# A change to a kernel

A Trainium2 kernel in raw Bass. Each change is traced through the code before it is run; then its result is given, and at the end why.

## The inputs

From the reference program:

~~~python
D_MODEL = 1024
BATCH = 1
SEQ = 512
DEPTH = 2
DEC_BATCH = 8
DEC_SEQ = 8
PAST_LEN = 256
PAGE_SIZE = 128
N_A = DEPTH // 2
N_B = DEPTH - N_A
CONV_W = 31
N_HEADS = 16
N_KV = 4
GROUP = N_HEADS // N_KV
HEAD_DIM = D_MODEL // N_HEADS
KV_W = N_KV * HEAD_DIM
Q_W = N_HEADS * HEAD_DIM
L_CMP = 32
STRIDE = 16
CMP_R = L_CMP // STRIDE
CMP_HID = 2 * HEAD_DIM
L_SEL = 64
TOP_N = 16
WINDOW = 512
Q_BLK = 128
D_FF = (8 * D_MODEL + 3 * 256 - 1) // (3 * 256) * 256
N_MOD = 6 * DEPTH + 4
EPS = 1e-6
FORCE = 1e3
NEG = -1e30
kernel_name = 'yoco_conformer_nsa_decoder_step'
~~~

The reference program's inputs, by name, type and shape:

~~~text
x_prompt: float32 [1, 512, 1024]
x_sample: float32 [8, 8, 1024]
cache_kv: float32 [20, 128, 4, 4, 64]
page_table: int32 [8, 2]
state_win: float32 [8, 256, 2, 4, 64]
state_conv: float32 [1, 8, 30, 1024]
c_prompt: float32 [1, 1024]
c_sample: float32 [8, 1024]
w_ada: float32 [1024, 16384]
b_ada: float32 [16384]
norm_g: float32 [2, 2, 1024]
conv_w_pw1: float32 [1, 1024, 2048]
conv_b_pw1: float32 [1, 2048]
conv_w_dw: float32 [1, 31, 1024]
conv_b_dw: float32 [1, 1024]
conv_ln_g: float32 [1, 1024]
conv_ln_b: float32 [1, 1024]
conv_w_pw2: float32 [1, 1024, 1024]
ffn_w_up: float32 [2, 1024, 5632]
ffn_w_down: float32 [2, 2816, 1024]
kv_norm_g: float32 [1024]
w_kv: float32 [1024, 1536]
w_cmp1: float32 [2, 32, 64, 128]
w_cmp2: float32 [2, 128, 64]
pe_cmp: float32 [2, 32, 64]
nsa_w_in: float32 [1, 1024, 1072]
nsa_w_o: float32 [1, 1024, 1024]
final_norm_g: float32 [1024]
~~~

## The kernel

This version passes the check below. Parts that the changes do not touch are left out, as marked.

~~~python
from contextlib import ExitStack
import concourse.bass as bass
from concourse import mybir
F32 = mybir.dt.float32
F32R = mybir.dt.float32r
I32 = mybir.dt.int32
ACT = mybir.ActivationFunctionType
ALU = mybir.AluOpType
AX = mybir.AxisListType
P = 128
D = 1024
DC = D // P
TP = 512
NB, NT = 8, 8
TS = NB * NT
T = TP + TS
HT = T // 2
CW = 31
# ... lines 19 to 30 left out
NKS = PAST + TS
# ... lines 32 to 38 left out
UNITS = []
for _j in range(DC):
    UNITS += [("pw1", 0, DC, _j * P, P), ("pw1", 0, DC, D + _j * P, P)]
U_PW2 = len(UNITS)
# ... lines 43 to 64 left out
STEPS = (CW + 3) // 4
# ... lines 66 to 79 left out
assert len(STRIP_PLAN) == U_PW2
# ... lines 81 to 91 left out
def _back(n):
    steps = len(_blocks(n))
    out = []
    for x_ in range(0, steps, 2):
        out += [("turn", n, y) for y in range(x_, min(x_ + 2, steps))]
        if x_:
            out += [("prod", n, x_ - 2), ("prod", n, x_ - 1)]
    return out + [("prod", n, steps - 1)]
def _attention_plan():
    plan, items = [], []
    def put(m):
        plan.append(m)
        if m[0] == "s_prod" or m[0] == "prod" and m[2] == len(_blocks(m[1])) - 1:
            items.append(("sample" if m[0] == "s_prod" else "prompt", m[1]))
            plan.append(("out", len(items) - 1, 0))
    for j in range(len(PROMPTS) + 1):
        more = j < len(PROMPTS)
        new = [("score", j, a) for a in range(4)] + [("cmp", j, 0)] if more else []
        old = _back(j - 1) if j else [("s_gates", 0, 0), ("p_gates", 0, 0)] + [("vc", h, 0) for h in range(4)]
        seq = new[:1]
        for k in range(1, len(new)):
            seq += old[:1] + new[k:k + 1]
            old = old[1:]
        smp = []
        for b in range(NB):
            if SMP_BACK[b] == j:
                smp += [("s_turn", b, 0), ("s_turn", b, 1), ("s_prod", b, 0), ("s_oturn", b, 0)]
        for b in range(NB):
            if SMP_FRONT[b] == j:
                smp += [("s_keys", b, 0), ("s_keys", b, 1), ("s_score", b, 0), ("s_weigh", b, 0)]
        rest, n_old, n_smp = [], 0, 0
        while n_old < len(old) or n_smp < len(smp):
            if n_smp < len(smp) and (n_smp * max(len(old), 1) < n_old * len(smp) or n_old == len(old)):
                rest.append(smp[n_smp])
                n_smp += 1
            else:
                rest.append(old[n_old])
                n_old += 1
        if more:
            rest.insert(4, ("weigh", j, 0))
        for m in seq + rest:
            put(m)
    return plan, items
ATT, ITEMS = _attention_plan()
SLOT = {m: k for k, m in enumerate(m for m in ATT if m[0] in ("score", "cmp", "s_score"))}
TURN = {m: k for k, m in enumerate(m for m in ATT if m[0] in
                                   ("turn", "s_turn", "s_oturn", "s_keys", "s_gates", "p_gates", "vc"))}
PROD = {m: k for k, m in enumerate(m for m in ATT if m[0] == "prod")}
ORD = {it: k for k, it in enumerate(ITEMS)}
assert TURN[("s_gates", 0, 0)] % 2 == 0 and TURN[("p_gates", 0, 0)] % 2 == 1
def freed(m):
    same = [k for k in TURN if k[0] == "turn" and TURN[k] < TURN[m] and TURN[k] % 4 == TURN[m] % 4]
# ... lines 144 to 150 stand in the diff
    ctx = ExitStack()
    with ctx:
        sems = {}
        def S(name):
            if name not in sems:
                sems[name] = ctx.enter_context(nc.semaphore(name))
            return sems[name]
        base = [(nc.sbuf_base + 31) // 32 * 32]
        def at(name, shape, off, dt=F32):
            return nc.alloc_sbuf_tensor_at(name, shape, dt, offset=off)
        def place(name, shape, dt=F32):
            n = 4
            for s in shape[1:]:
                n *= s
            off = base[0]
            base[0] += (n + 31) // 32 * 32
            return at(name, shape, off, dt)
        def region(nbytes):
            off = base[0]
            base[0] += (nbytes + 31) // 32 * 32
            return off
        x = place("x", [P, DC, T])
        rH = region(2 * DC * T * 4)
        Hh = at("Hh", [P, DC, T], rH, F32R)
        Hl = at("Hl", [P, DC, T], rH + DC * T * 4, F32R)
        sqb = at("sqb", [P, DC, T], rH)
        xf = at("xf", [P, DC, T], rH)
        xrows = at("xrows", [P, 3, D], rH + DC * T * 4)
        rF = region(2 * FHC * T * 4)
        ah = at("ah", [P, FHC, T], rF, F32R)
        al = at("al", [P, FHC, T], rF + FHC * T * 4, F32R)
        u_p = at("u_p", [P, DC, CW - 1 + TP], rF)
        u_s = at("u_s", [P, DC, CW - 1 + NT, NB], rF + DC * (CW - 1 + TP) * 4)
        y = at("y", [P, DC, T], rF + (DC * (CW - 1 + TP) + DC * NB * (CW - 1 + NT)) * 4)
        assert DC * (CW - 1 + TP) + DC * NB * (CW - 1 + NT) + DC * T <= 2 * FHC * T
        us4 = at("us4", [P, 4, (CW - 1 + NT) * NB], rF + (DC * (CW - 1 + TP) + DC * NB * (CW - 1 + NT) + DC * T) * 4)
        assert (DC * (CW - 1 + TP) + DC * NB * (CW - 1 + NT) + DC * T + 4 * NB * (CW - 1 + NT)) <= 2 * FHC * T
        up4 = at("up4", [P, 4, TP + 4 * STEPS], rH + DC * T * 4)
        rows0 = at("rows0", [P, 5, P], rF + DC * (CW - 1 + TP) * 4 + DC * NB * (CW - 1 + NT) * 4)
        srows = at("srows", [P, 2, D], rF + (DC * (CW - 1 + TP) + DC * NB * (CW - 1 + NT) + 3 * T) * 4)
        kvT = at("kvT", [P, 12, T], rF)
        qT = at("qT", [P, DC, T], rF + 12 * T * 4)
        Oh = at("Oh", [P, DC, T], rF + 12 * T * 4, F32R)
        Ol = at("Ol", [P, DC, T], rF + 4 * T * 4, F32R)
        off = rF + 20 * T * 4
# ... lines 196 to 243 left out
        oTs = at("oTs", [P, DC, TS], rR2)
# ... lines 245 to 247 left out
        rS = region(DC * TS * 4)
        ada_rows = [at(f"adarow{i}", [P, 4, P], (rMu, rS)[i]) for i in range(2)]
        fs = at("fs", [P, DC, TS], rS)
        qs = at("qs", [P, 2, NB, G, NT], rS)
        rG = region(2 * D * 4)
        stage = at("stage", [P, 2, D], rG)
# ... lines 254 to 259 left out
        wdT = place("wdT", [P, CW * DC])
# ... lines 261 to 268 left out
        epst = place("epst", [P, 1])
        scrap = place("scrap", [P, 1])
# ... lines 271 to 274 left out
        rtmp = place("rtmp", [P, 2, TS])
# ... lines 276 to 282 left out
        ps = ctx.enter_context(nc.psum_tensor("ps", [P, 8, 512], F32))
# ... lines 284 to 292 left out
        def end_unit(g):
            return [U_PW2, U_FFN[0] + F_UNITS + 2 * FHC, U_WO, U_FFN[1] + F_UNITS + 2 * FHC][g] + DC - 2
# ... lines 295 to 300 left out
        def smp_cols(t_):
            return t_[:, 1, HT - TS:HT].rearrange("p (b t) -> p b t", b=NB)
# ... lines 303 to 305 left out
        tile_done, tile_free = S("tile_done"), S("tile_free")
# ... lines 307 to 325 left out
        xi_rows = [P, P, P, P, TS, 120, 120]
        def rows_in(bk):
# ... lines 328 to 330 left out
            return stage[0:n, k, :] if k < 2 else xrows[0:n, k - 2, :]
# ... lines 332 to 337 left out
        CMP_MID = {3: [("turn", 0)], 4: [("turn", 2)], 5: [("hidden", 0)], 6: [("turn", 4)], 7: [("turn", 6)],
                   8: [("hidden", 1)]}
        CMP_END = {2: [("bias", 0)], 3: [("turn", 1)], 4: [("turn", 3)], 5: [("keys", 0)], 6: [("turn", 5)],
                   7: [("turn", 7)], 8: [("keys", 1)], 9: [("pairs", 0)], 11: [("prompt", 0)]}
# ... lines 342 to 352 left out
        def _(sp):
# ... lines 354 to 379 left out
            for u in range(2, U_PW2):
                if u < U_PW2 - 1:
# ... lines 382 to 384 left out
            assert u_next == U_PW2 + RING
# ... lines 386 to 424 left out
        def _(pool):
# ... lines 426 to 440 left out
            nc.gpsimd.memset(epst[:], EPS).then_inc(S("const"), 1)
            nc.gpsimd.memset(cpad[:], 0.0).then_inc(S("const"), 1)
            nc.gpsimd.memset(u_p[:, :, 0:CW - 1], 0.0).then_inc(S("const"), 1)
# ... lines 444 to 446 left out
            nc.gpsimd.memset(us4[96:P, :, (CW - 4 + NT) * NB:], 0.0).then_inc(S("wd4"), 1)
# ... lines 448 to 457 left out
            pool.wait_ge(tile_done, U_PW2)
            nc.gpsimd.memset(up4[96:P, :, TP + 4 * STEPS - 8:], 0.0).then_inc(S("up4_pad"), 1)
            pool.wait_ge(S("cr_ev"), 2)
            pool.dma_start(o["conv_prompt"][0, 0], stage[0:CW - 1, 0, :]).then_inc(S("cr_out"), 16)
            for t in range(NT):
                pool.dma_start(o["conv_sample"][0, :, CW - 1 - NT + t, :], stage[NB * t:NB * t + NB, 1, :]).then_inc(S("cr_out"), 16)
            pool.wait_ge(tile_done, U_PW2 + 1)
# ... lines 465 to 480 left out
            for b in range(NB):
                if b == 2:
                    for n in range(1 + NB):
                        pool.wait_ge(tile_done, U_FFN[0] + 6 * (n + 1))
                        if n == 0:
                            pool.dma_start(o["conv_sample"][0, :, 0:CW - 1 - NT, :],
                                           a["state_conv"][0, :, NT:CW - 1, :]).then_inc(S("thru"), 16)
# ... lines 488 to 503 left out
            pool.wait_ge(tile_free, U_KV + 10)
            for par in range(2):
                pool.dma_start(Ksw[64 * par:64 * par + 64], kvT[64 - 64 * par:128 - 64 * par, 0:4, 0:TP]).then_inc(S("ksw_in"), 16)
            for tb in range(5):
                pool.wait_ge(S("rt_ev"), 5 * tb + 3)
                if tb < 4:
                    pool.dma_start(kvp[tb], stage[:, tb % 2, :]).then_inc(S(f"kv_out{tb % 2}"), 16)
                    pool.wait_ge(S("rt_ev"), 5 * tb + 5)
                    pool.dma_start(wps[tb], winst[:, tb % 2, :]).then_inc(S(f"kv_out{tb % 2}"), 16)
                else:
                    pool.dma_start(kvs, stage[0:TS, 0, :]).then_inc(S("kv_out0"), 16)
# ... lines 515 to 523 left out
            for what, n, _x in ATT:
# ... lines 525 to 536 left out
            for tb in range(5):
                n = P if tb < 4 else TS
# ... lines 539 to 542 left out
                pool.dma_start(dst, stage[0:n, tb % 2, :]).then_inc(S(f"y_out{tb % 2}"), 16)
# ... lines 544 to 547 left out
        def _(act):
            A = nc.scalar.activation
            def split_hi(u, ub=None):
# ... lines 551 to 561 left out
                A(wh[:, u % RING, 0:K, 0:w], raw[:, u % RING, 0:K, 0:w], ACT.Copy).then_inc(hi_ready, 1)
            def strip_out(s_, turned):
                if s_ is not None:
# ... lines 565 to 567 left out
                    A(row_of(s_), strip_bank(s_), ACT.Copy).then_inc(ada_row, 1)
# ... lines 569 to 573 left out
            def root0():
                A(scrap[:], epst[:], ACT.Sqrt).then_inc(S("st_tb"), 1)
                act.wait_ge(S("st_c0"), 2)
                A(halves(r[:]), stats0, ACT.Sqrt, scale=1.0 / D, bias=epst[:]).then_inc(S("st_rms"), 1)
# ... lines 578 to 589 left out
            def root_half(g, h):
                act.wait_ge(S("st_ck"), 2 * g + h + 1)
                A(half(r, h), statsh(h), ACT.Sqrt, scale=1.0 / D, bias=epst[:]).then_inc(S("st_rms"), 1)
# ... lines 593 to 599 left out
            def end_stage(g):
                u = end_unit(g)
                act.wait_ge(S("st_tb"), g + 1)
                A(scrap[:], epst[:], ACT.Sqrt).then_inc(S("st_tb"), 1)
# ... lines 604 to 618 left out
                if g == 3:
                    for tb in range(2):
                        act.wait_ge(S("f_pe"), tb + 1)
                        A(stage[:, tb].rearrange("p (b f) -> p b f", b=2), ps[:, 2 * tb:2 * tb + 2, :], ACT.Copy).then_inc(S("fe_act"), 1)
                else:
                    act.wait_ge(S("n_s"), 3 * g + 3)
                    A(Hh[:, :, TP:T], fs[:], ACT.Copy).then_inc(S("n_hi"), 1)
                for cc in range(DC):
                    hi_half(g, 1, cc)
            def norm3_hi():
# ... lines 629 to 631 left out
                A(Hh[:, :, TP:T], fs[:], ACT.Copy).then_inc(S("n3_hi"), 1)
# ... lines 633 to 654 left out
            A(cpad[:, :, 0:1 + NB], ps[:, 6, 0:72].rearrange("p (b k) -> p k b", k=DC), ACT.Copy).then_inc(S("vec_act"), 1)
            def block_out(bk, at_=1):
# ... lines 657 to 661 left out
                else:
                    dst = u_s[:, 4 * at_:4 * at_ + 4, 0:CW - 1, 4 * (bk - 5):4 * (bk - 4)].rearrange("p c t b -> p c b t")
                    src = src.rearrange("p c (b t) -> p c b t", b=4)
                A(dst, src, ACT.Copy).then_inc(S("xi_act"), 1)
# ... lines 666 to 684 left out
            def norm0_smp(q):
                act.wait_ge(S("n0_s"), 3 * q + 3)
                A(Hh[:, 4 * q:4 * q + 4, TP:T], fs[:, 4 * q:4 * q + 4], ACT.Copy).then_inc(S("n0_hi"), 1)
# ... lines 688 to 703 left out
            def sample_rows(j):
# ... lines 705 to 707 left out
                act.wait_ge(tile_free, 2 * (j + 1))
                if j:
                    act.wait_ge(S("cs_pe"), j)
                for g in range(4):
                    for sh in range(4):
                        n = (CW - 1 + NT - sh) * NB
                        A(us4[32 * sh:32 * sh + 32, g, 0:n], u_s[32 * g:32 * g + 32, j, sh:, :].rearrange("p t b -> p (t b)"),
                          ACT.Copy).then_inc(S("us4_in"), 1)
            def sample_out(j):
                act.wait_ge(S("cs_pe"), j + 1)
                A(y[:, j, TP:T].rearrange("p (b t) -> p t b", b=NB), ps[:, conv_bank(j), 2 * P:2 * P + TS].rearrange("p (t b) -> p t b", b=NB),
                  ACT.Identity, bias=vT[:, R_BDW + j:R_BDW + j + 1]).then_inc(S("cs_ev"), 1)
            s_ = STRIPS_FIRST
            for j in range(DC):
                for k in range(2):
                    u = 2 * j + k
                    if STRIP_PLAN[u] > 1:
                        strip_out(s_, s_ - 1)
                        s_ += 1
                    if k == 1:
                        act.wait_ge(tile_done, u + 1)
                        if j >= 2:
                            act.wait_ge(tile_free, 2 * (j - 1))
                        else:
                            act.wait_ge(S("n0_lo"), 10)
                        A(halves(t2[:, j % 2, :]), tile(u), ACT.Sigmoid,
                          bias=vT[:, R_B1 + DC + j:R_B1 + DC + j + 1]).then_inc(S("sig"), 1)
                    if u == 1:
                        split_hi(3)
                        strip_out(s_, None)
                        for h in range(2):
                            block_out(6, h)
                        s_ += 1
                    if u:
                        split_hi(u + SPLIT_AHEAD)
                    if u in CONV_AT:
                        sample_out(CONV_AT[u])
                    if STRIP_PLAN[u]:
                        strip_out(s_, s_ - 1)
                        s_ += 1
                    if u in ROWS_AT:
                        sample_rows(ROWS_AT[u])
            act.wait_ge(S("up4_pad"), 1)
            act.wait_ge(tile_free, U_PW2)
            for g in range(4):
                for sh in range(4):
                    n = min(TP + 4 * STEPS - 4, CW - 1 + TP - sh)
                    A(up4[32 * sh:32 * sh + 32, g, 0:n], u_p[32 * g:32 * g + 32, DC - 1, sh:sh + n], ACT.Copy).then_inc(S("up4_in"), 1)
                if g == 1:
                    sample_out(DC - 2)
            strip_out(s_, s_ - 1)
            s_ += STRIPS_TAIL
# ... lines 760 to 772 stand in the diff
                    A(half(sqb[:, cc], h), half(y[:, cc], h), ACT.Square).then_inc(S("ln_sq"), 1)
            def ln_root(h):
                act.wait_ge(S("ln_ss"), h + 1)
                A(half(r, h), ps[:, 4 + h, 0:HT], ACT.Sqrt, scale=1.0 / D, bias=epst[:]).then_inc(S("ln_rms"), 1)
            def ln_hi(h):
                for cc in range(DC):
                    act.wait_ge(S("ln_t"), DC * h + cc + 1)
                    A(half(y[:, cc], h), half(t2[:, cc % 2], h), ACT.Silu, scale=vT[:, R_LNG + cc:R_LNG + cc + 1],
# ... lines 781 to 787 stand in the diff
            ln_squares(0, 0, DC)
            ln_squares(1, 0, 4)
# ... lines 790 to 795 stand in the diff
                split_hi(U_PW2 + m + SPLIT_AHEAD)
                square(0, m)
            def ffn(layer):
                act.wait_ge(S("n_lo"), 17 * (1 if layer == 0 else 3))
                for hf in range(2):
                    u0 = U_FFN[layer] + hf * F_UNITS
                    q0 = (2 * layer + hf) * FHC
                    for p in range(FHC):
                        ua, q = u0 + 2 * p, q0 + p
                        t = t2[:, q % 2, :]
                        act.wait_ge(tile_done, ua + 1)
                        split_hi(ua + SPLIT_AHEAD)
                        if q >= 2:
                            act.wait_ge(S("ff_lo"), q - 1)
                        A(halves(t), tile(ua), ACT.Silu).then_inc(S("ff_silu"), 1)
                        split_hi(ua + 1 + SPLIT_AHEAD)
                        act.wait_ge(tile_free, ua + 2)
                        A(ah[:, p, :], t, ACT.Copy).then_inc(S("ff_hi"), 1)
                        if layer == 0 and hf == 0 and 0 <= p - FFN_PAIR <= STRIPS_FFN:
                            n = N_STRIP - STRIPS_FFN + p - FFN_PAIR
                            strip_out(n if n < N_STRIP else None, n - 1 if p > FFN_PAIR else None)
                            for k in range(2 * n + RING_ADA, min(2 * n + RING_ADA + 2, 2 * N_STRIP)):
                                load_ada(act, k)
                    for m in range(DC - 2 if hf else DC):
                        split_hi(u0 + 2 * FHC + m + SPLIT_AHEAD)
                        if hf:
                            square(1 + 2 * layer, m)
            end_stage(0)
            ffn(0)
            end_stage(1)
            def cmp_turn(b):
                act.wait_ge(S("ct_pe"), b + 1)
                if b == 4:
                    act.wait_ge(S("hs_pe"), 2)
                A(CPv[:, :, b % 4].rearrange("p f h n -> p h n f"),
                  ps[:, 7, :].rearrange("p (h n f) -> p h n f", h=NKV, f=8), ACT.Copy).then_inc(S("cp_act"), 1)
            def cmp_hidden(g2):
                n = 4 * NKV * NCS
                for t in range(2):
                    act.wait_ge(S("hs_pe"), 2 * g2 + t + 1)
                    if t == 0 and g2 == 1:
                        act.wait_ge(S("kc_pe"), 1)
                    dst = t2[:, 1, 0:n] if t == 0 else hv_s[:, g2 * n:(g2 + 1) * n]
                    A(dst, ps[:, 6 + t, 0:n], ACT.Silu, bias=peb[:, t:t + 1]).then_inc(S("hc"), 1)
            def cmp_bias():
                act.wait_ge(S("hp_pe"), 1)
                A(peb[:], ps[:, 6, 0:2], ACT.Copy).then_inc(S("hc"), 1)
# ... lines 843 to 846 left out
            def compress(steps):
                for what, arg in steps:
                    if what == "bias":
                        cmp_bias()
                    elif what == "turn":
# ... lines 852 to 860 left out
            def rows_out(k):
                tb, g3 = k // 3, k % 3
                n = P if tb < 4 else TS
# ... lines 864 to 869 left out
                dst = stage[0:n, tb % 2, 512 * g3:512 * g3 + 512] if g3 < 2 else winst[0:n, tb % 2, :]
                A(dst, src, ACT.Copy).then_inc(S("rt_ev"), 1)
                if g3:
                    A(vrow[0:n, tb, g3 - 1].rearrange("p h d -> p (h d)"), src[:, 256:512], ACT.Copy).then_inc(S("rt_ev"), 1)
# ... lines 874 to 884 left out
            act.wait_ge(tile_free, u + 1)
# ... lines 886 to 894 left out
            def evacuate(m):
# ... lines 896 to 899 left out
                if what == "turn":
# ... lines 901 to 903 left out
                    A(PT[j % 4][0:K], src[0:K], ACT.Copy).then_inc(S("pt_act"), 1)
                elif what == "p_gates":
                    A(gates[:].rearrange("p i h r -> p i (h r)"),
                      src[:, 0:4 * 48].rearrange("p (i f) -> p i f", i=4), ACT.Copy).then_inc(S("pt_act"), 1)
                elif what == "vc":
                    A(vc_s[:, 2 * n:2 * n + 2].rearrange("p b h d -> p (b h d)"), src[0:NCS], ACT.Copy).then_inc(S("pt_act"), 1)
                elif what == "s_keys":
                    if n:
                        act.wait_ge(S("sc_pe"), SLOT[("s_score", n - 1, 0)] + 1)
                    A(KT[:, x_], src.rearrange("p (a e q) -> p a e q", a=2, e=2), ACT.Copy).then_inc(S("pt_act"), 1)
                elif what == "s_turn":
                    if n:
                        act.wait_ge(S("s_pv"), n)
                    A(PTs[:, 3 * x_:3 * x_ + 2].rearrange("p a q -> p (a q)"), src[:, 0:256], ACT.Copy).then_inc(S("s_pta"), 1)
                    if x_ == 0:
                        A(PTs[0:NCS, 6], src[0:NCS, 384:512], ACT.Copy).then_inc(S("s_pta"), 1)
                    A(PTs[0:TS, 3 * x_ + 2], src[0:TS, 256:384], ACT.Copy).then_inc(S("pt_act"), 1)
                elif what == "s_oturn":
                    q = src[0:HD, 0:P].rearrange("p (c r t) -> p c r t", c=DC, r=2)
                    A(oTs[0:HD, :, NT * n:NT * n + NT], q[:, :, 0], ACT.Copy).then_inc(S("o_smp"), 1)
                    A(oTs[HD:P, :, NT * n:NT * n + NT], q[:, :, 1], ACT.Copy).then_inc(S("pt_act"), 1)
            for at_, m in enumerate(ATT):
# ... lines 926 to 942 left out
                elif what == "out" and ITEMS[n][0] == "prompt":
                    q = ITEMS[n][1]
                    kv, i = KVI(q)
                    act.wait_ge(S("pv"), PROD[("prod", q, len(_blocks(q)) - 1)] + 1)
                    A(Oh[:, 2 * kv:2 * kv + 2, P * i:P * i + P],
                      ps[:, 6 + n % 2, 0:2 * P].rearrange("p (g q) -> p g q", g=2), ACT.Copy).then_inc(S("o_hi"), 1)
                elif m in TURN and TURN[m] % 2:
                    evacuate(m)
                if at_ == SPLIT_WO:
                    smp_done(act)
                    A(Oh[:, :, TP:T], oTs[:], ACT.Copy).then_inc(S("os_hi"), 1)
                if at_ in WO_AT:
                    split_hi(U_WO + WO_AT[at_])
# ... lines 956 to 961 left out
            for tb in range(2, 5):
                n = P if tb < 4 else TS
                act.wait_ge(S("f_pe"), tb + 1)
                act.wait_ge(S(f"y_out{tb % 2}"), 16 * (tb // 2))
                A(stage[0:n, tb % 2, 512:1024], ps[0:n, 2 * (tb % 3) + 1, :], ACT.Copy).then_inc(S("fe_act"), 1)
        @block.vector
        def _(dve):
# ... lines 969 to 1004 left out
            def residual_hi(g, m):
# ... lines 1006 to 1009 left out
                V.tensor_tensor(rtmp[:, m % 2, :].rearrange("p (b t) -> p b t", b=NB),
                                t[:, 1, HT - TS:HT].rearrange("p (b t) -> p b t", b=NB),
                                mods[:, gt, 1:].unsqueeze(2).to_broadcast([P, NB, NT]), ALU.mult).then_inc(S("r_s"), 1)
                V.scalar_tensor_tensor(x[:, m, HT:TP], t[:, 1, 0:TP - HT], mods[:, gt, 0:1], x[:, m, HT:TP],
                                       ALU.mult, ALU.add).then_inc(tile_free, 1)
                dve.wait_ge(S("r_s"), DC * rs + m + 1)
                V.tensor_tensor(x[:, m, TP:T], x[:, m, TP:T], rtmp[:, m % 2, :], ALU.add).then_inc(x_upd, 1)
            def end_stage(g):
# ... lines 1018 to 1067 left out
                V.tensor_tensor(f3, f3, r[:, TP:T].unsqueeze(1).to_broadcast([P, DC, TS]), ALU.mult).then_inc(S("n_s"), 1)
# ... lines 1069 to 1079 left out
            def norm3():
# ... lines 1081 to 1086 left out
                V.tensor_tensor(fs[:], fs[:], r[:, TP:T].unsqueeze(1).to_broadcast([P, DC, TS]), ALU.mult).then_inc(S("n3_s"), 1)
# ... lines 1088 to 1104 left out
            def residual(rs, m, u):
# ... lines 1106 to 1109 left out
                V.tensor_tensor(rtmp[:, m % 2, :].rearrange("p (b t) -> p b t", b=NB),
                                t[:, 1, HT - TS:HT].rearrange("p (b t) -> p b t", b=NB),
# ... lines 1112 to 1114 left out
                V.scalar_tensor_tensor(x[:, m, HT:TP], t[:, 1, 0:TP - HT], mods[:, g, 0:1], x[:, m, HT:TP],
                                       ALU.mult, ALU.add).then_inc(tile_free, 1)
# ... lines 1117 to 1141 left out
            for g in range(4):
                for sh in range(4):
                    V.tensor_copy(wd4[32 * sh:32 * sh + 32, g, 0:(CW - sh + 3) // 4, :],
                                  wd_k[32 * g:32 * g + 32, sh:CW:4, :]).then_inc(S("vec_dve"), 1)
# ... lines 1146 to 1153 left out
            def norm0(q):
# ... lines 1155 to 1166 left out
                V.tensor_tensor(fs[:, c4, :], fs[:, c4, :], r[:, TP:T].unsqueeze(1).to_broadcast([P, 4, TS]), ALU.mult).then_inc(S("n0_s"), 1)
# ... lines 1168 to 1188 left out
            split_lo(2)
            dve.wait_ge(S("const"), 4)
            taps = S("conv")
            odd_sum = r[:, 0:TP]
            def glu(j):
                ua = 2 * j
                if j:
                    split_lo(ua + SPLIT_AHEAD)
                dve.wait_ge(S("sig"), j + 1)
                ta, sg, b1 = tile(ua), t2[:, j % 2, :], vT[:, R_B1 + j:R_B1 + j + 1]
                n0 = CW - 1
                V.scalar_tensor_tensor(u_p[:, j, n0:n0 + HT], ta[:, 0, :], b1, sg[:, 0:HT], ALU.add, ALU.mult).then_inc(S("glu_p"), 1)
                V.scalar_tensor_tensor(u_p[:, j, n0 + HT:n0 + TP], ta[:, 1, 0:TP - HT], b1, sg[:, HT:TP],
                                       ALU.add, ALU.mult).then_inc(S("glu_p"), 1)
                V.scalar_tensor_tensor(u_s[:, j, n0:, :].rearrange("p t b -> p b t"), ta[:, 1, TP - HT:HT].rearrange("p (b t) -> p b t", b=NB), b1,
                                       sg[:, TP:T].rearrange("p (b t) -> p b t", b=NB), ALU.add, ALU.mult).then_inc(tile_free, 2)
                split_lo(ua + SPLIT_AHEAD if j == 0 else ua + 1 + SPLIT_AHEAD)
            def tap_tiles(j):
                dve.wait_ge(S("cs_pe"), j - 1)
                V.tensor_tensor(taps4[:, j % 2], sel32[:].unsqueeze(1).unsqueeze(1).to_broadcast([P, 4, STEPS, 32]),
                                wd4[:, :, :, j:j + 1].to_broadcast([P, 4, STEPS, 32]), ALU.mult).then_inc(S("taps_dve"), 1)
            per = 4
            for j in range(DC - 1):
                glu(j)
                if j == 3:
                    dve.wait_ge(S("xi_pe"), 7)
                dve.wait_ge(S("glu_p"), 2 * (j + 1))
                n0 = (CW + 1) * j
                acc, wj = [y[:, j, 0:TP], odd_sum], [wdT[:, k * DC + j:k * DC + j + 1] for k in range(3)]
                V.tensor_scalar(acc[0], u_p[:, j, 0:TP], wj[0], vT[:, R_BDW + j:R_BDW + j + 1],
                                ALU.mult, ALU.add).then_inc(taps, 1)
                if j == 0:
                    dve.wait_ge(S("n0_lo"), 10)
                else:
                    dve.wait_ge(taps, n0)
                V.tensor_scalar(acc[1], u_p[:, j, 1:1 + TP], wj[1], None, ALU.mult).then_inc(taps, 1)
                dve.wait_ge(taps, n0 + 1)
                V.scalar_tensor_tensor(acc[0], u_p[:, j, 2:2 + TP], wj[2], acc[0], ALU.mult, ALU.add).then_inc(taps, 1)
                if j == 0:
                    split_lo(2 * j + 1 + SPLIT_AHEAD)
                def tap_loop(k0, k1):
                    with dve.Fori(0, (k1 - k0) // per) as i:
                        for k in range(k0, k0 + per):
                            dve.wait_ge(taps, i * per + (n0 + k - 1))
                            V.scalar_tensor_tensor(acc[k % 2], u_p[:, j, bass.ds(i * per + k, TP)],
# ... lines 1234 to 1243 stand in the diff
                V.tensor_tensor(acc[0], acc[0], acc[1], ALU.add).then_inc(taps, 1)
                if 1 <= j < DC - 2:
                    tap_tiles(j + 1)
            dve.wait_ge(S("cs_pe"), DC - 1)
            dve.wait_ge(tile_free, U_PW2)
            for g in range(4):
                for sh in range(4):
                    n = (CW - 1 + NT - sh) * NB
                    V.tensor_copy(us4[32 * sh:32 * sh + 32, g, 0:n],
                                  u_s[32 * g:32 * g + 32, DC - 1, sh:, :].rearrange("p t b -> p (t b)")).then_inc(S("us4_dve"), 1)
            dve.wait_ge(S("cs_ev"), DC)
            dve.wait_ge(taps, (CW + 1) * (DC - 1))
            dve.wait_ge(S("pc_ev"), 1)
            for h in range(2):
                dve.wait_ge(S("ln_mu"), h + 1)
                for cc in range(DC):
                    V.tensor_tensor(half(y[:, cc], h), half(y[:, cc], h), half(mu, h), ALU.subtract).then_inc(S("ln_yc"), 1)
            def ln_t(h, cc):
                if cc >= 2:
                    dve.wait_ge(S("ln_s"), DC * h + cc - 1)
                V.tensor_tensor(half(t2[:, cc % 2], h), half(y[:, cc], h), half(r, h), ALU.mult).then_inc(S("ln_t"), 1)
            for h in range(2):
                dve.wait_ge(S("ln_rms"), h + 1)
                V.reciprocal(half(r, h), half(r, h)).then_inc(S("ln_r"), 1)
                dve.wait_ge(S("ln_r"), h + 1)
                dve.wait_ge(S("ln_yc"), 2 * DC)
                ln_t(h, 0)
                ln_t(h, 1)
                for cc in range(DC):
                    if cc + 2 < DC:
                        ln_t(h, cc + 2)
                    dve.wait_ge(S("ln_hi"), DC * h + cc + 1)
                    V.tensor_tensor(half(Hl[:, cc], h), half(y[:, cc], h), half(Hh[:, cc], h).bitcast(F32), ALU.subtract).then_inc(S("ln_lo"), 1)
            dve.wait_ge(ada_ev, 8 * 3)
            for m in range(DC - 2):
                residual(0, m, U_PW2 + m)
                split_lo(U_PW2 + m + SPLIT_AHEAD)
                add_square(0, m)
            def ffn(layer):
                for hf in range(2):
                    u0 = U_FFN[layer] + hf * F_UNITS
                    q0 = (2 * layer + hf) * FHC
                    for p in range(FHC):
                        q = q0 + p
                        split_lo(u0 + 2 * p + SPLIT_AHEAD)
# ... lines 1289 to 1291 left out
                        V.tensor_tensor(t, tile(u0 + 2 * p + 1), t, ALU.mult).then_inc(tile_free, 2)
# ... lines 1293 to 1332 left out
            def compress(steps):
                for what, arg in steps:
                    if what == "turn":
# ... lines 1336 to 1340 left out
            for f in range(12):
# ... lines 1342 to 1344 left out
                V.tensor_copy(halves(kvT[:, KV_SLOT[f], :]), tile(u)).then_inc(tile_free, 1)
                split_lo(u + SPLIT_AHEAD)
                if f == 9:
                    dve.wait_ge(tile_free, u + 1)
                compress(CMP_END.get(f, []))
            dve.wait_ge(tile_free, U_IN)
            norm3()
            cmp_prompt_out()
            for t in range(DC):
# ... lines 1354 to 1356 left out
                for par in range(2):
                    V.tensor_scalar(qs[64 * (kv % 2):64 * (kv % 2) + 64, kv // 2, :, 2 * (t % 2) + par, :],
                                    smp_cols(tile(u)[64 * par:64 * par + 64]), -SCALE, None,
                                    ALU.mult).then_inc(S("q_dve") if par == 0 else tile_free, 1)
# ... lines 1361 to 1364 left out
            dve.wait_ge(tile_free, u)
            V.tensor_copy(halves(t2[0:3 * NH, 0, :]), tile(u, 3 * NH)).then_inc(tile_free, 1)
            dve.wait_ge(tile_free, u + 1)
            def scores(n, a):
# ... lines 1369 to 1372 left out
                if n >= 2 and a == 0:
                    dve.wait_ge(S("pt_pe"), TURN[("turn", n - 2, len(_blocks(n - 2)) - 1)] + 1)
# ... lines 1375 to 1412 left out
            def s_scores(b):
                k = SLOT[("s_score", b, 0)]
                bank, nm = 2 * (k % 2), nminS[:, b % 2, :]
# ... lines 1416 to 1421 left out
                V.tensor_tensor_reduce(out=Ps[:, b % 2, 0, :], in0=ps[:, bank, 0:NKS], in1=tabs[:, b, :],
                                       scale=1.0, scalar=3.0e38, op0=ALU.add, op1=ALU.min,
                                       accum_out=nm[:, 1:2]).then_inc(S("s_z"), 1)
                V.tensor_tensor(z, ps[:, bank, NKS:NKS + NCS], tabc[:], ALU.add).then_inc(S("s_z"), 1)
                V.tensor_tensor_reduce(out=Ps[:, b % 2, 1, :], in0=ps[:, bank + 1, 0:NKS], in1=tabs[:, b, :],
# ... lines 1427 to 1440 left out
            def evacuate(m):
# ... lines 1442 to 1445 left out
                if what == "turn":
# ... lines 1447 to 1450 left out
                elif what == "s_gates":
                    tm = t2[:, 1, 0:3 * TS].rearrange("p (f t) -> p f t", t=NT)
                    V.tensor_tensor(tm, src[:, 0:3 * TS].rearrange("p (f t) -> p f t", t=NT),
# ... lines 1454 to 1462 left out
                elif what == "s_turn":
# ... lines 1464 to 1468 left out
                    V.tensor_copy(PTs[0:TS, 3 * x_ + 2], src[0:TS, 256:384]).then_inc(S("pt_dve"), 1)
# ... lines 1470 to 1476 left out
            for at_, m in enumerate(ATT):
# ... lines 1478 to 1488 left out
                elif what == "out":
                    kind, q = ITEMS[n]
# ... lines 1491 to 1506 left out
                if at_ in WO_AT:
                    split_lo(U_WO + WO_AT[at_])
# ... lines 1509 to 1516 left out
            for tb in range(2, 5):
                n = P if tb < 4 else TS
                dve.wait_ge(S("f_pe"), tb + 1)
                dve.wait_ge(S(f"y_out{tb % 2}"), 16 * (tb // 2))
                V.tensor_copy(stage[0:n, tb % 2, 0:512], ps[0:n, 2 * (tb % 3), :]).then_inc(S("fe_dve"), 1)
        @block.tensor
        def _(pe):
# ... lines 1524 to 1526 left out
            def dense(u, hi, lo, ready=None, tiles=1, midway=None, ahead=None):
                K, w = UNITS[u][2], UNITS[u][4]
                pe.wait_ge(lo_ready, u + tiles)
                if u + tiles > RING:
                    pe.wait_ge(tile_free, u + tiles - RING)
# ... lines 1532 to 1563 left out
            def turn_strip(s_):
                pe.wait_ge(ada_row, s_ + 1)
                if convs:
                    pe.wait_ge(S("cs_ev"), convs)
# ... lines 1568 to 1570 left out
            def sum_chunk(src, cc, done, n=DC, bank=6):
                for h in range(2):
                    last = M(ps[:, bank + h, 0:HT], ones[:], src[:, h * HT:(h + 1) * HT], start=(cc == 0), stop=(cc == n - 1))
                last.then_inc(done, 1)
# ... lines 1575 to 1585 left out
            def last_pair(g, hi, lo):
                u0 = end_unit(g)
                K = UNITS[u0][2]
                for h in range(2):
                    for u in (u0, u0 + 1):
                        if h == 0:
                            pe.wait_ge(lo_ready, u + 1)
                            pe.wait_ge(tile_free, u + 1 - RING)
# ... lines 1594 to 1598 left out
            def first_three(g):
                u0 = end_unit(g) + 2
                pe.wait_ge(lo_ready, u0 + 2)
                pe.wait_ge(tile_free, u0 + 2 - RING)
# ... lines 1603 to 1609 left out
                pe.wait_ge(tile_free, u0 + 3 - RING)
# ... lines 1611 to 1657 left out
            sum_chunk(sqb[:, 0, :], 0, S("st_c0"), DC - 3, bank=4)
# ... lines 1659 to 1661 left out
            sum_chunk(sqb[:, 4, :], 4, S("st_c0"), DC - 3, bank=4)
            turn_strip(1)
            strip_half(2, 0)
            strip_half(2, 1)
            turn_strip(2)
            strip_half(3, 0)
            pe.wait_ge(S("st_rms"), 1)
            pe.wait_ge(S("xi_dve"), 5)
            pe.wait_ge(S("xi_act"), 5)
            def normed0(cc):
                pe.wait_ge(S("n0_lo"), cc + 2 + cc // 4)
            def first_strips(k):
                if k == 1:
                    strip_half(3, 1)
                    turn_strip(3)
                elif k == 4:
                    block_in(5)
                elif k == 6:
                    strip_half(4, 0)
            s_ = STRIPS_FIRST + STRIPS_AHEAD
            def next_strip():
                nonlocal s_
                strip(s_)
                turn_strip(s_ - 1)
                s_ += 1
            def sample_conv(j):
                pe.wait_ge(S("taps_in") if j < 2 else S("taps_dve"), j + 1 if j < 2 else j - 1)
                pe.wait_ge(S("us4_in") if j < DC - 1 else S("us4_dve"), 16 * (j + 1) if j < DC - 1 else 16)
                for i in range(STEPS):
                    for g in range(4):
                        last = M(ps[32 * g:32 * g + 32, conv_bank(j), 2 * P:2 * P + TS], taps4[:, j % 2, g, i, :],
                                 us4[:, g, 4 * i * NB:(4 * i + NT) * NB], start=(i == 0), stop=(i == STEPS - 1))
                last.then_inc(S("cs_pe"), 1)
            dense(0, Hh, Hl, normed0, tiles=2, ahead=first_strips)
            strip_half(4, 1)
            block_in(6)
            pe.wait_ge(S("xi_act"), 9)
            for u in range(2, U_PW2):
                dense(u, Hh, Hl, midway=next_strip if STRIP_PLAN[u] > 1 else None)
                if u in CONV_AT:
                    pe.wait_ge(ada_ev, 4 * (s_ - 1))
                    sample_conv(CONV_AT[u])
                    convs += 1
                if STRIP_PLAN[u]:
                    next_strip()
# ... lines 1707 to 1726 stand in the diff
            turn_strip(s_ - 1)
            pe.wait_ge(ada_ev, 4 * s_)
            for i in range(STEPS):
                for g in range(4):
                    last = M(ps[32 * g:32 * g + 32, 7, 0:TP], taps4[:, (DC - 1) % 2, g, i, :], up4[:, g, 4 * i:4 * i + TP],
                             start=(i == 0), stop=(i == STEPS - 1))
            last.then_inc(S("pc_pe"), 1)
            sample_conv(DC - 1)
            convs += 1
            sum_y(DC - 2)
            pe.wait_ge(S("cs_ev"), DC)
            pe.wait_ge(S("pc_ev"), 1)
            sum_chunk(y[:, DC - 1, :], DC - 1, S("ln_pe"), bank=4)
            for h in range(2):
                pe.wait_ge(S("ln_mu"), 2)
                for cc in range(DC):
                    pe.wait_ge(S("ln_sq"), DC * h + cc + 1)
                    last = M(ps[:, 4 + h, 0:HT], ones[:], half(sqb[:, cc], h), start=(cc == 0), stop=(cc == DC - 1))
                last.then_inc(S("ln_ss"), 1)
            pe.wait_ge(S("cr_ev"), 2)
            def first_pw2():
                u0 = U_PW2
                pe.wait_ge(lo_ready, u0 + 2)
                for h in range(2):
                    for k in range(DC):
                        pe.wait_ge(S("ln_lo"), DC * h + k + 1)
                        for u in (u0, u0 + 1):
                            last = block_of(u, k, h, Hh, Hl, DC)
                            if h == 1 and k == DC - 1:
                                last.then_inc(tile_done, 1)
                    pe.wait_ge(lo_ready, u0 + 3)
                    for k in range(DC):
                        last = block_of(u0 + 2, k, h, Hh, Hl, DC)
                last.then_inc(tile_done, 1)
            def updated(u0, hi, lo, g, ready, tiles, begin=None):
                if begin:
                    begin()
                else:
                    dense(u0, hi, lo, ready, tiles=tiles)
                for m in range(DC if g is None else DC - 2):
                    if m >= tiles:
                        dense(u0 + m, hi, lo)
                if g is not None:
                    last_pair(g, hi, lo)
            updated(U_PW2, Hh, Hl, 0, None, RING, first_pw2)
# ... lines 1772 to 1844 left out
            def compress(steps):
                for what, arg in steps:
                    if what == "bias":
                        cmp_bias()
                    elif what == "turn":
# ... lines 1850 to 1860 left out
            def rows(k):
                tb, g3 = k // 3, k % 3
                n = P if tb < 4 else TS
# ... lines 1864 to 1902 left out
            def turn(m):
# ... lines 1904 to 1909 left out
                bank = free_turn(m)
                K = P if br < 2 else NCP
                for g in range(G):
                    src = Pp[:, n % 2, 2 * g + br, kb * P:(kb + 1) * P] if br < 2 else Pc[:, n % 2, g, :]
                    last = tr(ps[0:K, bank, g * P:(g + 1) * P], src)
                last.then_inc(S("pt_pe"), 1)
            def product(n, x_):
# ... lines 1917 to 1922 left out
                turned(pe, ("turn", n, x_))
                v = vrow[:, kb, br, kv, :] if br < 2 else vc_p[0:NCP, kv, :]
                K = P if br < 2 else NCP
                for par in range(2):
                    last = M(ps[64 * par:64 * par + 64, 6 + it % 2, 0:2 * P], v,
                             PT[TURN[("turn", n, x_)] % 4][0:K].rearrange("p (g q) -> p g q", g=G)[:, par::2, :],
                             start=(x_ == 0), stop=(x_ == len(steps) - 1))
                last.then_inc(S("pv"), 1)
            def s_keys(m):
                _w, b, br = m
                bank = free_turn(m)
                pe.wait_ge(S(f"s_in{b % 3}"), 48 * (b // 3 + 1))
                rows_ = (Cs, Cw)[br]
                for kp in range(2):
                    for par in range(2):
                        q = (2 * kp + par) * P
                        last = tr(ps[:, bank, q:q + P], rows_[b % 3][:, par, kp * P:(kp + 1) * P])
                last.then_inc(S("pt_pe"), 1)
            def s_scores(b):
                k = SLOT[("s_score", b, 0)]
                bank = 2 * (k % 2)
# ... lines 1944 to 1948 left out
                for br in range(2):
                    for kv in range(NKV):
                        b64, o32 = 64 * (kv % 2), 32 * kv
                        M(ps[o32:o32 + 32, bank + br, 0:PAST], q[kv],
                          KT[b64:b64 + 64, br, kv // 2].rearrange("p e q -> p (e q)"), start=True, stop=True)
                    for kv in range(NKV):
                        b64, o32 = 64 * (kv % 2), 32 * kv
                        M(ps[o32:o32 + 32, bank + br, PAST:NKS], q[kv], kvT[b64:b64 + 64, 2 * br + kv // 2, TP:T],
                          start=True, stop=True)
                for kv in range(NKV):
                    b64, o32 = 64 * (kv % 2), 32 * kv
                    last = M(ps[o32:o32 + 32, bank, NKS:NKS + NCS], q[kv], kcT_s[b64:b64 + 64, kv // 2, b, :],
                             start=True, stop=True)
                last.then_inc(S("sc_pe"), 1)
            def s_turn(m):
# ... lines 1964 to 1967 left out
                bank = free_turn(m)
                for kb in range(3):
                    K = P if kb < 2 else TS
                    last = tr(ps[0:K, bank, kb * P:(kb + 1) * P], Ps[:, b % 2, br, kb * P:kb * P + K])
                if br == 0:
                    last = tr(ps[0:NCS, bank, 384:512], Pcs[:, b % 2, 0:NCS])
                last.then_inc(S("pt_pe"), 1)
            def s_product(b):
# ... lines 1976 to 1983 left out
                for x_ in range(7):
                    for kv in range(NKV):
# ... lines 1986 to 1988 left out
                        elif x_ % 3 == 2:
                            lhs, rhs = PTs[0:TS, x_, o32], vrow[0:TS, 4, x_ // 3, kv, :]
# ... lines 1991 to 1994 left out
            def s_out_turn(m):
                b = m[1]
                pe.wait_ge(S("o_free"), ORD[("sample", b)] + 1)
                bank = free_turn(m)
                tr(ps[0:HD, bank, 0:P], So[:]).then_inc(S("pt_pe"), 1)
            pe.wait_ge(tile_free, U_WO)
# ... lines 2001 to 2003 left out
            for m in ATT:
# ... lines 2005 to 2009 left out
                elif what == "turn":
                    turn(m)
                elif what == "prod":
# ... lines 2013 to 2023 left out
                elif what == "s_gates":
                    bank = free_turn(m)
                    pe.wait_ge(S("q_act"), DC + 1)
                    pe.wait_ge(S("expd_in"), 16)
                    for br in range(3):
                        last = M(ps[:, bank, TS * br:TS * br + TS], expd[:, br, :], t2[0:3 * NH, 0, TP:T], start=True, stop=True)
                    last.then_inc(S("pt_pe"), 1)
                elif what == "p_gates":
                    bank = free_turn(m)
                    for i in range(4):
                        last = tr(ps[:, bank, 48 * i:48 * i + 48], t2[0:3 * NH, 0, P * i:P * i + P])
                    last.then_inc(S("pt_pe"), 1)
                elif what == "vc":
                    bank = free_turn(m)
# ... lines 2038 to 2040 left out
                    for e_ in range(2):
                        for h in range(NKV):
                            q = NCS * (NKV * (2 * n + e_) + h)
                            last = M(ps[0:NCS, bank, e_ * 256 + HD * h:e_ * 256 + HD * h + HD],
# ... lines 2045 to 2047 left out
            pe.wait_ge(S("o_free"), len(ITEMS))
            updated(U_WO, Oh, Ol, 2, None, RING)
            ffn(1)
            def turn_final(tb, cc):
                n = P if tb < 4 else TS
                return tr(ps[0:n, 2 * (tb % 3) + cc // 4, (cc % 4) * P:(cc % 4 + 1) * P], xf[:, cc, tb * P:tb * P + n])
            stat_half(3, 1)
            pe.wait_ge(tile_free, NU)
# ... lines 2056 to 2121 left out
~~~

## The check

Each version is built for the chip and then run in the instruction-level simulator with its race detector on. The run must end, and the outputs must be finite and agree with the reference within bounds. A version can fail by a data race, a semaphore race, a deadlock, NaN or inf, wrong values, a read of memory that it has not written, or a refusal by the build. The simulator fills memory that was never written with NaN and refuses most reads of bytes that still belong to an earlier tile.

## Change 1, to the kernel above

~~~diff
--- before.py
+++ after.py
@@ -144,7 +144,7 @@
     return PROD[("prod",) + same[-1][1:]] + 1 if same else 0
 SPLIT_WO = ATT.index(("s_oturn", NB - 1, 0))
 N_LAST = len(PROMPTS) - 1
-WO_AT = {ATT.index(("prod", N_LAST, 0)): 0, ATT.index(("prod", N_LAST, 1)): 1, ATT.index(("out", len(ITEMS) - 1, 0)): 2}
+WO_AT = {ATT.index(("turn", N_LAST, 1)): 0, ATT.index(("prod", N_LAST, 0)): 1, ATT.index(("out", len(ITEMS) - 1, 0)): 2}
 assert min(WO_AT) > SPLIT_WO
 KV_SLOT = {4: 0, 5: 1, 8: 2, 9: 3, 0: 4, 1: 5, 2: 6, 3: 7, 6: 8, 7: 9, 10: 10, 11: 11}
 def build(nc, a, o, c):
@@ -760,13 +760,11 @@
             strip_out(None, s_ - 1)
             for n in range(2 * s_ + 1, 2 * s_ + RING_ADA):
                 load_ada(act, n)
+            A(scrap[:], epst[:], ACT.Sqrt).then_inc(S("ln_tb"), 1)
             act.wait_ge(S("pc_pe"), 1)
             A(y[:, DC - 1, 0:TP], ps[:, 7, 0:TP], ACT.Identity,
               bias=vT[:, R_BDW + DC - 1:R_BDW + DC]).then_inc(S("pc_ev"), 1)
             sample_out(DC - 1)
-            act.wait_ge(S("cr_pe"), 1)
-            A(stage[0:CW - 1, 0, :].rearrange("p (b f) -> p b f", b=2), ps[0:CW - 1, 0:2, :], ACT.Copy).then_inc(S("cr_ev"), 1)
-            A(stage[0:TS, 1, :].rearrange("p (b f) -> p b f", b=2), ps[0:TS, 2:4, :], ACT.Copy).then_inc(S("cr_ev"), 1)
             def ln_squares(h, c0, c1):
                 for cc in range(c0, c1):
                     act.wait_ge(S("ln_yc"), DC * h + cc + 1)
@@ -781,7 +779,6 @@
                       bias=vT[:, R_LNB + cc:R_LNB + cc + 1]).then_inc(S("ln_s"), 1)
                     act.wait_ge(S("ln_s"), DC * h + cc + 1)
                     A(half(Hh[:, cc], h), half(y[:, cc], h), ACT.Copy).then_inc(S("ln_hi"), 1)
-            A(scrap[:], epst[:], ACT.Sqrt).then_inc(S("ln_tb"), 1)
             act.wait_ge(S("ln_pe"), DC)
             for h in range(2):
                 A(half(mu, h), ps[:, 4 + h, 0:HT], ACT.Copy, scale=1.0 / D).then_inc(S("ln_mu"), 1)
@@ -790,6 +787,9 @@
             ln_root(0)
             ln_squares(1, 4, DC)
             ln_root(1)
+            act.wait_ge(S("cr_pe"), 1)
+            A(stage[0:CW - 1, 0, :].rearrange("p (b f) -> p b f", b=2), ps[0:CW - 1, 0:2, :], ACT.Copy).then_inc(S("cr_ev"), 1)
+            A(stage[0:TS, 1, :].rearrange("p (b f) -> p b f", b=2), ps[0:TS, 2:4, :], ACT.Copy).then_inc(S("cr_ev"), 1)
             ln_hi(0)
             ln_hi(1)
             for m in range(DC - 2):
@@ -1234,10 +1234,10 @@
                                                    wdT[:, bass.ds(i * (per * DC) + (k * DC + j), 1)], acc[k % 2],
                                                    ALU.mult, ALU.add).then_inc(taps, 1)
                 if j == DC - 2:
-                    tap_loop(3, 3 + 3 * per)
+                    tap_loop(3, 3 + 5 * per)
                     glu(DC - 1)
                     tap_tiles(DC - 1)
-                    tap_loop(3 + 3 * per, CW)
+                    tap_loop(3 + 5 * per, CW)
                 else:
                     tap_loop(3, CW)
                 dve.wait_ge(taps, n0 + CW)
@@ -1707,20 +1707,20 @@
             pe.wait_ge(ada_ev, 4 * (s_ - 1))
             sample_conv(DC - 2)
             convs += 1
+            pe.wait_ge(tile_free, U_PW2)
+            def sum_y(cc):
+                pe.wait_ge(S("cs_ev"), cc + 1)
+                pe.wait_ge(S("conv"), (CW + 1) * (cc + 1))
+                sum_chunk(y[:, cc, :], cc, S("ln_pe"), bank=4)
+            for cc in range(DC - 2):
+                sum_y(cc)
             next_strip()
-            pe.wait_ge(tile_free, U_PW2)
             for cc in range(DC):
                 tr(ps[0:CW - 1, cc // 4, (cc % 4) * P:(cc % 4 + 1) * P], u_p[:, cc, TP:TP + CW - 1])
             for cc in range(DC):
                 last = tr(ps[0:TS, 2 + cc // 4, (cc % 4) * P:(cc % 4 + 1) * P],
                           u_s[:, cc, CW - 1:, :].rearrange("p t b -> p (t b)"))
             last.then_inc(S("cr_pe"), 1)
-            def sum_y(cc):
-                pe.wait_ge(S("cs_ev"), cc + 1)
-                pe.wait_ge(S("conv"), (CW + 1) * (cc + 1))
-                sum_chunk(y[:, cc, :], cc, S("ln_pe"), bank=4)
-            for cc in range(DC - 2):
-                sum_y(cc)
             pe.wait_ge(S("taps_dve"), DC - 2)
             pe.wait_ge(S("up4_in"), 16)
             pe.wait_ge(S("cs_ev"), DC - 1)
~~~

### Trace

1. The hunks in order:
 - `WO_AT`: the WO splits 0 and 1 go from `prod 0`/`prod 1` to `turn 1`/`prod 0` of the last prompt.
 - ACT: the dummy Sqrt on `scrap` (`ln_tb`) moves before the `pc_pe` wait. The two `cr_ev` copies (banks 0-3 to `stage`) leave their place after `sample_out(DC - 1)`.
 - ACT: the old dummy Sqrt goes.
 - ACT: the `cr_ev` copies return after `ln_root(1)`.
 - DVE: the tap loop of j=6 is cut at 23 instead of 15 (`taps`, `glu(7)`, `tap_tiles(7)`).
 - PE: `sum_y(0..5)` (banks 4, 5) and the `tile_free` wait go before `next_strip()`; the transposes into banks 0-3 follow it.

2. `WO_AT`. `_back` gives turn0, turn1, turn2, turn3, prod0, prod1 and so on (turn2, prod0 with three steps). All keys exist and are distinct, in order 0, 1, 2. Does `assert min(WO_AT) > SPLIT_WO` still hold? At the last j `new` is empty and samples are merged in proportion. If M sample entries stood there, the last would be put only once n_old*M > (M-1)*len(old). M is at least 4, so that is past three quarters of `old`, after prod0, and the old assert would have failed. So no sample stands at the last j, and turn1 lies after every `s_oturn`. The assert holds.

3. Can the earlier split block? ACT does `split_hi(U_WO)` at the turn1 entry and DVE does `split_lo` at the same plan entry, so DVE waits only on ACT work at or before turn1. PE needs no WO tile until `updated(U_WO...)` after all of ATT. The raw load's gate and the bodies of the splits are left out; the printed plan shows no cycle. Small risk stays.

4. Tap loop. CW=31, per=4. The first call covers 3..22, (23-3)/4 = 5 trips; the second 23..30, 2 trips; total 28 taps, as before. With n0=192, k=3 waits 194; k=22 waits 213; k=23 waits 214, met once tap 21 has completed, and tap 21 wrote the same `acc[1]`. Last k=30 waits 221. The closing `dve.wait_ge(taps, n0 + CW)` is 223 = 192+31. Counts agree.

5. Does the later `glu(7)` starve anything? It waits `sig` 8, from ACT at u=15, which waits `tile_done` 16 and `tile_free` 12. Tile 15 on PE needs earlier frees (glu(6) gives 14) and its splits, all before the cut. `tap_tiles(7)` waits `cs_pe` 6, from `sample_conv(5)`. No cycle.

6. PE sums first. `pe.wait_ge(tile_free, U_PW2)` = 16 stands ahead of them, so any DVE reads of tile banks 4-5 are over. `sum_y(5)` needs `cs_ev` 6 and `conv` 192. `sample_out(5)` is in ACT's loop, since only 6 and 7 are issued outside it; conv 192 is j=5's last increment. Neither needs the moved strip. `next_strip()` then waits `cs_ev` 7 in `turn_strip`; ACT gives that at `if g == 1: sample_out(DC - 2)`, before its `strip_out(s_, s_-1)`. No deadlock.

7. Does the strip now clobber the open sum groups? By the Trainium skill's PSUM page a `first_mm` in the same bank clears bits. The strip's bank line is left out. But strips run as `midway` inside dense units whose tiles cycle through the low banks, and the passing code already issues `turn_strip(s_ - 1)` between sums 5 and 6. The transposes use banks 0-3. Nothing printed puts a strip into 4 or 5.

8. Is `mu` safe, sharing `rMu` with `ada_rows[0]`? ACT writes it after `ln_pe` 8, which follows the last `turn_strip` that reads `ada_rows[0]` on PE, and matmuls complete in order. Closed.

9. Late `cr_ev`. ACT reaches it after `ln_root(1)`, needing `ln_ss` 2. PE issues those sums before `pe.wait_ge(S("cr_ev"), 2)`, so no cycle. Bank 0-3 contents must last: between, PE writes 7, the sample conv bank and 4-5; `first_pw2` is behind `cr_ev` 2. Pool's DMA also waits `cr_ev` 2, and its next wait is `tile_done` U_PW2+1. `cr_pe` comes before the last sums, so ACT finds it met. `stage` has no printed user between.

10. Sqrt dummy. It reads `epst` and writes `scrap`, as before; no printed wait names `ln_tb`. Identity, Copy and Square follow, filler functions by the ScalarE page, then `ln_root`'s Sqrt; loads are placed by the compiler anyway. Values do not change.

11. Ranking: no certain fault. The riskiest access is bank 0-3 living longer, closed by `pe.wait_ge(S("cr_ev"), 2)`; next is the sum group opened over the strip, closed only by indirect evidence on its bank, and the WO split moved ahead. The forecast is a pass.

Verdict before the run: it passes the check (chance of passing: 86 in 100).

### Result

The version passed the check.

## Why change 1 passed

A near version read memory that it had not written, or went out of bounds:

~~~text
RuntimeError: Attempt to read data for sbuf tensor taps4_123 (id: 80) accessed memory that's potentially conflicting with
  - stage_120 (line 160, 
~~~

From that version to this one:

~~~diff
--- before.py
+++ after.py
@@ -761,7 +761,4 @@
             for n in range(2 * s_ + 1, 2 * s_ + RING_ADA):
                 load_ada(act, n)
-            act.wait_ge(S("cr_pe"), 1)
-            A(stage[0:CW - 1, 0, :].rearrange("p (b f) -> p b f", b=2), ps[0:CW - 1, 0:2, :], ACT.Copy).then_inc(S("cr_ev"), 1)
-            A(stage[0:TS, 1, :].rearrange("p (b f) -> p b f", b=2), ps[0:TS, 2:4, :], ACT.Copy).then_inc(S("cr_ev"), 1)
             A(scrap[:], epst[:], ACT.Sqrt).then_inc(S("ln_tb"), 1)
             act.wait_ge(S("pc_pe"), 1)
@@ -791,4 +788,7 @@
             ln_squares(1, 4, DC)
             ln_root(1)
+            act.wait_ge(S("cr_pe"), 1)
+            A(stage[0:CW - 1, 0, :].rearrange("p (b f) -> p b f", b=2), ps[0:CW - 1, 0:2, :], ACT.Copy).then_inc(S("cr_ev"), 1)
+            A(stage[0:TS, 1, :].rearrange("p (b f) -> p b f", b=2), ps[0:TS, 2:4, :], ACT.Copy).then_inc(S("cr_ev"), 1)
             ln_hi(0)
             ln_hi(1)
~~~

The version could most easily have broken in the two `cr_ev` copies into `stage`. The near version's message says that a read of `taps4` met memory potentially conflicting with `stage`. The placement of `taps4` is not printed, so the overlap of bytes is known from the message only.

In the near version the copies stood before the `pc_pe` wait and waited only for `cr_pe` 1. PE gives that at the last transpose, before the prompt convolution and `sample_conv(DC - 1)`, which both read `taps4[:, 1]`. The reader is likely one of these; the message cuts off before naming it.

Here the copies follow `sample_out(DC - 1)`, whose `act.wait_ge(S("cs_pe"), j + 1)` asks for 8. Only `sample_conv(DC - 1)` gives the eighth increment. PE issues it after the prompt convolution, and the Trainium skill's TensorE page says that matmuls complete in program order, so both readers are done. `ln_root(1)` adds `ln_ss` 2, issued later still on PE. The kernel before the change had the same `cs_pe` protection. The move is safe at the other end because `first_pw2` stands behind `pe.wait_ge(S("cr_ev"), 2)`.

The rule, that shared bytes may be overwritten only after their last reader, comes from the message; the order comes from the code.

On a chip. No chip run of this version is shown, and a pass in the simulator leaves that open.

The trace in hindsight. The forecast was right, but its reasons only partly cover the risk. Step 9 decided it: it has `ln_ss` 2 ahead of the copies and `cr_ev` 2 behind them. It treated the danger as banks 0-3 living longer, and "`stage` has no printed user between" leaves out that `stage` shares bytes with `taps4`; the `cs_pe` 8 wait is not named.

Step 10 is false in "Identity, Copy and Square follow, filler functions by the ScalarE page": that page lists relu, copy, identity and abs as filler, not Square.

Step 7 rested on the left-out strip bank, step 8 on the left-out place of `mu`, and step 3 on left-out gates and split bodies. The pass settles these doubts for the simulator only. The counts 194, 213, 214, 221 and 223 recount correctly.

To carry over. When an evacuation into a reused SBUF buffer is moved along its queue, list every tensor sharing those bytes and find the wait that covers the last reader of each, besides the waits for the PSUM banks being read.
